# A change to a kernel

A Trainium2 kernel in Tile. Each change is traced through the code before it is run; then its result is given, and at the end why.

## The inputs

From the reference program:

~~~python
D_MODEL = 1024
BATCH = 1
SEQ = 512
DEPTH = 1
CHUNK = 64
GMLP_BLOCK = 128
GMLP_WIDTH = D_MODEL
GMLP_GROUPS = 8
GMLP_GROUP_DIM = GMLP_WIDTH // GMLP_GROUPS
MLSTM_HEADS = 4
MLSTM_HEAD_DIM = 256
MLSTM_WIDTH = MLSTM_HEADS * MLSTM_HEAD_DIM
CONV_K = 4
FFN_DIM = 4 * D_MODEL
EPS = 1e-6
OFF_U = 0
OFF_V = OFF_U + GMLP_WIDTH
OFF_Q = OFF_V + GMLP_WIDTH
OFF_K = OFF_Q + MLSTM_WIDTH
OFF_MV = OFF_K + MLSTM_WIDTH
OFF_O = OFF_MV + MLSTM_WIDTH
OFF_I = OFF_O + MLSTM_WIDTH
OFF_F = OFF_I + MLSTM_HEADS
OFF_GA = OFF_F + MLSTM_HEADS
OFF_GB = OFF_GA + D_MODEL
IN_COLS = OFF_GB + D_MODEL
kernel_name = "hybrid_gmlp_mlstm_adaln_block"
_first_inputs = setup_inputs
_narrow_inputs = setup_inputs
~~~

The reference program's inputs, by name, type and shape:

~~~text
x: float32 [1, 512, 1024]
c: float32 [1, 1024]
w_ada: float32 [1, 1024, 6144]
b_ada: float32 [1, 6144]
norm1_g: float32 [1, 1024]
w_in: float32 [1, 1024, 8200]
conv_w: float32 [1, 4, 2048]
conv_b: float32 [1, 2048]
mlstm_gate_b: float32 [1, 2, 4]
gmlp_ln_g: float32 [1, 1024]
gmlp_ln_b: float32 [1, 1024]
gmlp_ws: float32 [1, 8, 128, 128]
gmlp_bs: float32 [1, 8, 128]
mlstm_hn_g: float32 [1, 1024]
w_out: float32 [1, 1024, 1024]
norm2_g: float32 [1, 1024]
w_ff1: float32 [1, 1024, 4096]
w_ff2: float32 [1, 4096, 1024]
final_g: float32 [1024]
~~~

## The kernel

This version passes the check below. Parts that the changes do not touch are left out, as marked.

~~~python
from contextlib import ExitStack
import concourse.bass as bass
import concourse.tile as tile
from concourse import mybir
from concourse.masks import make_identity
from concourse._compat import with_exitstack
F32 = mybir.dt.float32
F32R = mybir.dt.float32r
BF16 = mybir.dt.bfloat16
AF = mybir.ActivationFunctionType
ALU = mybir.AluOpType
MS = {mybir.EngineType.PE, mybir.EngineType.DVE, mybir.EngineType.Activation, mybir.EngineType.Pool}
PSUM = bass.MemoryType.PSUM
P = 128
D = 1024
T = 512
KT = D // P
TB = T // P
H = 4
DH = 256
FF = 4096
EPS = 1e-6
NEG = -1e30
C_U, C_V, C_Q, C_K, C_MV, C_O, C_I, C_F, C_GA, C_GB = (
    0, 1024, 2048, 3072, 4096, 5120, 6144, 6148, 6152, 7176)
V_C = 0
# ... lines 27 to 32 left out
V_CB = 56
V_CW = 72
V_GBS = 136
V_GI = 144
V_GF = 145
NV = 146
ROW_PAD = 480
WSLOT = 1152
WAT = 12
@with_exitstack
def block_kernel(ctx, tc, vecs_d, rows_d, ws_d, x_d, w_ada, w_in, w_out, w_ff1, w_ff2, out_d):
    nc = tc.nc
    act, dve, pool, pe, sp = nc.scalar, nc.vector, nc.gpsimd, nc.tensor, nc.sync
    const = ctx.enter_context(tc.tile_pool(name="const", bufs=1))
    raws = ctx.enter_context(tc.tile_pool(name="raws", bufs=3))
    wpool = ctx.enter_context(tc.tile_pool(name="wpool", bufs=3))
    psum = ctx.enter_context(tc.tile_pool(name="psum", bufs=8, space=PSUM))
    def bank(nm):
        return psum.tile([P, 512], F32, tag="ps", name=nm)
    vecs = const.tile([P, NV], F32, name="vecs")
    ident = const.tile([P, P], F32, name="ident")
    make_identity(nc, ident)
    ones = const.tile([P, P], F32, name="ones")
    pool.memset(ones, 1.0)
    ones_b = const.tile([P, 2], BF16, name="ones_b")
    pool.memset(ones_b, 1.0)
    ones_r = const.tile([P, P], F32R, name="ones_r")
    dve.tensor_copy(out=ones_r, in_=ones)
    mhalf = const.tile([P, TB], F32, name="mhalf")
    pool.memset(mhalf, -0.5)
    def rsq(o, i):
        pool.tensor_scalar(out=o, in0=i, scalar1=EPS, scalar2=None, op0=ALU.add)
        pool.tensor_tensor(out=o, in0=o, in1=mhalf[:, 0:o.shape[-1]], op=ALU.pow)
    hs = const.tile([P, TB, H], F32, name="hs")
    ss2 = const.tile([P, TB], F32, name="ss2")
    rs2 = const.tile([P, TB], F32, name="rs2")
    const.tile([P, ROW_PAD // 4], F32, name="row_pad")
    a2 = const.tile([P, KT], F32, name="a2")
    b2 = const.tile([P, KT], F32, name="b2")
    bg = []
    def wtile(tg, nm, kk, n, at=0):
        slot = wpool.tile([P, WSLOT], F32R, tag=tg, name=nm)
        return slot[:, at:at + kk * n].rearrange("p (k c) -> p k c", k=kk)
    def load_split(src, kk, n, nm):
        raw = raws.tile([P, kk, n], F32, tag="raw", name="raw_" + nm)
        sp.dma_start(out=raw, in_=src.rearrange("(k p) c -> p k c", p=P))
        wh, wl = wtile("wh", "wh_" + nm, kk, n), wtile("wl", "wl_" + nm, kk, n)
        act.copy(out=wh, in_=raw)
        dve.tensor_sub(out=wl, in0=raw, in1=wh.bitcast(F32))
        if bg:
            bg.pop(0)()
        return wh, wl
    class Stream:
        def __init__(self, pieces, ahead):
            self.todo, self.done, self.ahead = list(pieces), [], ahead
        def prefetch(self, n):
            while self.todo and len(self.done) < n:
                self.done.append(load_split(*self.todo.pop(0)))
        def next(self):
            self.prefetch(self.ahead + 1)
            return self.done.pop(0)
    def pieces(w, col, n, nm):
        return [(w[k * P:(k + 2) * P, col:col + n], 2, n, f"{nm}{k}") for k in range(0, KT, 2)]
    def mm3(out, ah, al, bh, bl, start, stop):
        pe.matmul(out, lhsT=ah, rhs=bh, start=start, stop=False)
        pe.matmul(out, lhsT=ah, rhs=bl, start=False, stop=False)
        pe.matmul(out, lhsT=al, rhs=bh, start=False, stop=stop)
    xpool = ctx.enter_context(tc.tile_pool(name="xpool", bufs=1))
    yb = xpool.tile([P, TB, D], F32, name="yb")
    win = ExitStack()
    xnp = win.enter_context(tc.tile_pool(name="xnp", bufs=1))
    xh = [xnp.tile([P, T], F32R, name=f"xh{k}") for k in range(KT)]
    xl = [xnp.tile([P, T], F32R, name=f"xl{k}") for k in range(KT)]
    def block_fm(stream, nf, rh, rl, nm):
        banks = [bank(f"{nm}b{f}") for f in range(nf)]
        for k0 in range(0, KT, 2):
            wh, wl = stream.next()
            for f in range(nf):
                fs = slice(f * P, (f + 1) * P)
                for kk in range(2):
                    k = k0 + kk
                    mm3(banks[f], wh[:, kk, fs], wl[:, kk, fs], rh[k], rl[k], k == 0, k == KT - 1)
        stream.prefetch(stream.ahead)
        return banks
    def block_tm(stream, lh, ll, nm):
        banks = [bank(f"{nm}b{t}") for t in range(TB)]
        for k0 in range(0, KT, 2):
            wh, wl = stream.next()
            for t in range(TB):
                tsl = slice(t * P, (t + 1) * P)
                for kk in range(2):
                    k = k0 + kk
                    mm3(banks[t], lh[k][:, tsl], ll[k][:, tsl], wh[:, kk], wl[:, kk], k == 0, k == KT - 1)
        stream.prefetch(stream.ahead)
        return banks
    gpe = win.enter_context(tc.tile_pool(name="gates", bufs=1))
    li = gpe.tile([H, T], F32, name="li")
    lf = gpe.tile([H, T], F32, name="lf")
    glo = gpe.tile([64, T], F32, name="glo")
    st = ExitStack()
    stp = st.enter_context(tc.tile_pool(name="start", bufs=1, side="right"))
    araw = st.enter_context(tc.tile_pool(name="araw", bufs=8, side="right"))
    xs = [stp.tile([P, T], F32, name=f"xs{k}") for k in range(KT)]
    xt_banks = [bank(f"xt{k}") for k in range(KT - 1)]
    ss = stp.tile([P, TB], F32, name="ss")
    rs = stp.tile([P, TB], F32, name="rs")
    A1 = stp.tile([P, KT], F32, name="A1")
    B1 = stp.tile([P, KT], F32, name="B1")
    wg = stp.tile([P, KT, 8], F32, name="wg")
    wgs = stp.tile([P, KT, P], F32R, name="wgs")
    pool.memset(wgs.bitcast(F32), 0.0)
    CH = [(k, 1) for k in range(KT)]
    NC = len(CH)
    WARM = (9, 2, 4)
    DIRECT = [(4, 5, 6, 7)] + [()] * (NC - 1)
    NA = [1] + [2] * (NC - 1)
    AHEAD = 5
    ada_raw, w_raw, w_hl = {}, {}, {}
    def load_ada(c):
        k0, nk = CH[c]
        n = nk * P
        ada_raw[c] = []
        for kp in range(4):
            raw = araw.tile([P, 2, 2, n], F32, tag="araw", name=f"ar{c}{kp}")
            src = w_ada[kp * 256:(kp + 1) * 256, 0:2 * D].rearrange("(k p) (v c) -> p k v c", p=P, v=2)
            for kk in range(2):
                sp.dma_start(out=raw[:, kk], in_=src[:, kk, :, k0 * P:k0 * P + n])
            ada_raw[c].append(raw)
    def load_w(c, which):
        k0, nk = CH[c]
        col, n = ((C_Q, 512), (C_K, 256))[which]
        raw = stp.tile([P, nk, n], F32, tag="wraw", name=f"raw_s{c}{which}", bufs=5)
        sp.dma_start(out=raw, in_=w_in[k0 * P:(k0 + nk) * P, col:col + n].rearrange("(k p) c -> p k c", p=P))
        w_raw[(c, which)] = raw
    def s_tile(raw, c, which, nm):
        if which == 0:
            return wtile(nm, f"{nm}_s{c}0", *raw.shape[1:])
        return stp.tile(list(raw.shape), F32R, tag=nm + "1", name=f"{nm}_s{c}1", bufs=2)
    def round_w(c, which):
        raw = w_raw[(c, which)]
        wh = s_tile(raw, c, which, "wh")
        act.copy(out=wh, in_=raw)
        w_hl[(c, which)] = [wh]
    def sub_w(c, which):
        raw, wh = w_raw[(c, which)], w_hl[(c, which)][0]
        wl = s_tile(raw, c, which, "wl")
        dve.tensor_sub(out=wl, in0=raw, in1=wh.bitcast(F32))
        w_hl[(c, which)].append(wl)
    accs = {}
    def ada_rows(c, ks_):
# ... lines 183 to 185 left out
        if c not in accs:
            accs[c] = [stp.tile([P, 2, n], F32, tag=f"acc{q}", name=f"acc{c}{q}", bufs=2) for q in range(NA[c])]
# ... lines 188 to 195 left out
    cps = {}
    def sums(c, terms, first=True, last=True):
        nk = CH[c][1]
        if first:
            cps[c] = bank(f"cp{c}")
        todo = [(tile_, rhs, vi, f) for tile_, rhs in terms for vi in range(2) for f in range(nk)]
        for q, (tile_, rhs, vi, f) in enumerate(todo):
            o = nk * vi + f
            pe.matmul(cps[c][:, o:o + 1], lhsT=tile_[:, vi, f * P:(f + 1) * P], rhs=rhs, start=first and q == 0,
                      stop=last and q == len(todo) - 1)
    def raw_terms(c, ks_):
        return [(ada_raw[c][k // 2][:, k % 2], c_act[:, k:k + 1]) for k in ks_]
    def acc_terms(c):
        return [(acc, ones[:, 0:1]) for acc in accs[c]]
    def col_sums(c):
        sums(c, raw_terms(c, DIRECT[c]) + acc_terms(c))
    def scale_shift(c):
        k0, nk = CH[c]
        cp = cps[c]
        ks = slice(k0, k0 + nk)
        t1 = stp.tile([P, 2], F32, tag="t1", name=f"t1{c}", bufs=2)
        dve.scalar_tensor_tensor(out=t1[:, 0:nk], in0=cp[:, nk:2 * nk], scalar=1.0,
                                 in1=vecs[:, V_BSC1 + k0:V_BSC1 + k0 + nk], op0=ALU.add, op1=ALU.add)
        dve.tensor_add(out=B1[:, ks], in0=cp[:, 0:nk], in1=vecs[:, V_BSH1 + k0:V_BSH1 + k0 + nk])
        dve.tensor_mul(out=A1[:, ks], in0=t1[:, 0:nk], in1=vecs[:, V_N1 + k0:V_N1 + k0 + nk])
    def modulated(c):
        ks = range(CH[c][0], sum(CH[c]))
        for dst in (xh, xs):
            for k in ks:
                act.activation(dst[k], xt_banks[0] if k == 0 else xs[k], AF.Identity, scale=A1[:, k:k + 1],
                               bias=B1[:, k:k + 1])
    def low_x(k):
        dve.tensor_sub(out=xl[k], in0=xs[k], in1=xh[k].bitcast(F32))
    def mm_w(c, which, passes=range(3)):
        k0, nk = CH[c]
        wh, wl = w_hl[(c, which)]
        banks = qk_banks[4 * which:4 + 2 * which]
        for ps_ in passes:
            wx, xx = ((wh, xh), (wl, xh), (wh, xl))[ps_]
            for kk in range(nk):
                k = k0 + kk
                for f, bk in enumerate(banks):
                    pe.matmul(bk, lhsT=wx[:, kk, f * P:(f + 1) * P], rhs=xx[k], start=k == 0 and ps_ == 0,
                              stop=k == KT - 1 and ps_ == 2)
    def mm_gates(c):
        k0, nk = CH[c]
        for k in range(k0, k0 + nk):
            pe.matmul(g_bank, lhsT=wgs[:, k], rhs=xh[k], start=k == 0, stop=False)
            pe.matmul(g_bank, lhsT=wgs[:, k], rhs=xl[k], start=False, stop=k == KT - 1)
    xts = []
    for t in range(TB):
        xt = stp.tile([P, D], F32, tag="xt", name=f"xt_{t}", bufs=4)
        sp.dma_start(out=xt, in_=x_d[t * P:(t + 1) * P, :])
# ... lines 249 to 254 left out
    sp.dma_start(out=wg, in_=w_in[:, C_I:C_I + 8].rearrange("(k p) c -> p k c", p=P))
# ... lines 256 to 259 left out
    epsc = stp.tile([P, 1], F32, name="epsc")
    pool.memset(epsc, EPS)
    def gate_weights():
        for j in range(2):
            s0, d0, d1 = slice(4 * j, 4 * j + 4), slice(32 * j, 32 * j + 4), slice(64 + 32 * j, 68 + 32 * j)
            dve.tensor_copy(out=wgs[:, :, d0], in_=wg[:, :, s0])
            dve.tensor_sub(out=wgs[:, :, d1], in0=wg[:, :, s0], in1=wgs[:, :, d0].bitcast(F32))
    def transpose_x(t, k):
        pe.transpose(out=xt_banks[k][:, t * P:(t + 1) * P], in_=xts[t][:, k * P:(k + 1) * P], identity=ident)
    c_act = const.tile([P, KT], F32, name="c_act")
    with tc.manual_schedule(engines=MS):
        def warm(out, n):
            for _ in range(n):
                pe.matmul(out, lhsT=wgs[:, 0], rhs=wgs[:, 0:4].rearrange("p k c -> p (k c)")[:, 0:out.shape[-1]],
                          start=True, stop=True)
        warm(xt_banks[6], WARM[0])
        act.activation(c_act[:, 0:1], epsc, AF.Silu)
        for t in range(TB):
            sq = stp.tile([P, D], F32, tag="sq", name=f"sq_{t}", bufs=2)
# ... lines 279 to 297 left out
        act.copy(out=xs[2], in_=xt_banks[2])
# ... lines 299 to 309 left out
        act.copy(out=xs[3], in_=xt_banks[3])
# ... lines 311 to 314 left out
        act.copy(out=xs[4], in_=xt_banks[4])
        round_w(1, 0)
        act.copy(out=xs[5], in_=xt_banks[5])
        act.copy(out=xs[6], in_=xt_banks[6])
        round_w(1, 1)
        act.copy(out=xs[7], in_=xt_banks[7])
# ... lines 321 to 325 left out
        def rows_to(c, n):
            if c < NC:
                ada_rows(c, range(done[c], n))
                done[c] = n
# ... lines 330 to 356 left out
    ap_ = att.enter_context(tc.tile_pool(name="attn", bufs=1))
    gp = att.enter_context(tc.tile_pool(name="gatep", bufs=1, side="right"))
    qT, kT = [None] * 8, [None] * 8
    sel = gp.tile([32 + H, H, P], F32R, name="sel")
    mxr = gp.tile([32 + H, T], F32R, name="mxr")
# ... lines 362 to 365 left out
    for col, nm in ((C_GB, "gb0"), (C_O + 512, "o1"), (C_GB + 512, "gb1"), (C_V, "v0"),
                    (C_V + 512, "v1"), (C_U, "u0"), (C_U + 512, "u1"), (C_GA, "ga0"), (C_GA + 512, "ga1")):
        plan += pieces(w_in, col, 512, nm)
    NWO = 3
# ... lines 370 to 372 left out
    def evac_qk(ps_, dst, f, ch, nm, acc=None):
        if acc is None:
            acc = ap_.tile([P, T], F32, tag="cv", name="cv" + nm, bufs=3)
# ... lines 376 to 382 left out
        h_ = ap_.tile([P, T], F32R, tag=nm[0] + "h", name=nm + "h", bufs=5)
        l_ = ap_.tile([P, T], F32R, tag=nm[0] + "l", name=nm + "l", bufs=5)
        act.copy(out=h_, in_=acc)
        pool.tensor_sub(out=l_, in0=acc, in1=h_.bitcast(F32))
        dst[f] = (h_, l_)
    def gates_out():
        act.copy(out=glo, in_=g_bank[64:128, :])
        dve.scalar_tensor_tensor(out=li, in0=g_bank[0:4, :], scalar=vecs[0:4, V_GI:V_GI + 1], in1=glo[0:4, :],
                                 op0=ALU.add, op1=ALU.add)
        dve.scalar_tensor_tensor(out=lf, in0=g_bank[32:36, :], scalar=vecs[32:36, V_GF:V_GF + 1], in1=glo[32:36, :],
                                 op0=ALU.add, op1=ALU.add)
    def scratch(q):
        return yb[:, q // 2, (q % 2) * 512:(q % 2 + 1) * 512]
# ... lines 396 to 401 left out
    def weights(h):
        nb = bank(f"nm{h}")
        pe.matmul(nb, lhsT=sel[:, h, :], rhs=mxr, start=True, stop=True)
        w = ap_.tile([P, 10, P], F32, tag="wts", name=f"wts{h}", bufs=2)
        dg = ap_.tile([P, TB, P], F32, tag="cv", name=f"dg{h}", bufs=3)
# ... lines 407 to 419 left out
    def evac_v(banks, pr):
        h_ = ap_.tile([P, TB, 2, 258], F32R, tag="vh", name=f"vh{pr}")
        l_ = ap_.tile([P, TB, 2, 258], F32R, tag="vl", name=f"vl{pr}")
        pool.memset(h_[:, :, :, 256:258].bitcast(F32), 1.0)
        pool.memset(l_[:, :, :, 256:258].bitcast(F32), 0.0)
        for t in range(TB):
            src = banks[t].rearrange("p (h d) -> p h d", h=2)
            act.copy(out=h_[:, t, :, 0:256], in_=src)
            dve.tensor_sub(out=l_[:, t, :, 0:256], in0=src, in1=h_[:, t, :, 0:256].bitcast(F32))
        return h_, l_
    def scores(h):
        w, offs = weights(h)
        phs, pls = [], []
        for j in range(TB):
# ... lines 434 to 440 left out
            pt = ap_.tile([P, T], F32, tag="pt", name=f"pt{h}{j}", bufs=2)
# ... lines 442 to 444 left out
            ph = ap_.tile([P, n_], F32R, tag=f"ph{j}", name=f"ph{h}{j}", bufs=2)
            pl = ap_.tile([P, n_], F32R, tag=f"pl{j}", name=f"pl{h}{j}", bufs=2)
# ... lines 447 to 451 left out
    def attend(h, vh_, vl_, phs, pls, hn):
        hh = h % 2
        den = ap_.tile([P, TB], F32, tag="den", name=f"den{h}", bufs=2)
        stt = ap_.tile([P, TB, 6], F32, tag="bns", name=f"bns{h}", bufs=2)
        mv = ap_.tile([P, TB, 2], F32, tag="mv", name=f"mv{h}", bufs=2)
# ... lines 457 to 468 left out
        t2 = ap_.tile([P, TB], F32, tag="t2", name=f"t2{h}", bufs=2)
# ... lines 470 to 477 left out
    def sig_o(bk, half, t, pl_):
        so = pl_.tile([P, 512], F32, tag="cv" if half else "so", name=f"so{half}{t}", bufs=3 if half else 4)
        act.activation(so, bk, AF.Sigmoid)
        return so
    def evac_o(sos, half):
        for t in range(TB):
            so = sos(t)
            for hh in range(2):
                h = 2 * half + hh
                ysl = yb[:, t, h * DH:(h + 1) * DH]
                dve.scalar_tensor_tensor(out=ysl, in0=ysl, scalar=hs[:, t, h:h + 1],
                                         in1=so[:, hh * DH:(hh + 1) * DH], op0=ALU.mult, op1=ALU.mult)
    def evac_gb(banks, half, pl_):
        for t in range(TB):
            so = pl_.tile([P, 512], F32, tag="cv", name=f"sgb{half}{t}", bufs=3)
            act.activation(so, banks[t], AF.Sigmoid)
            ysl = yb[:, t, half * 512:(half + 1) * 512]
            dve.tensor_mul(out=ysl, in0=ysl, in1=so)
    hn = ap_.tile([P, D], F32, name="hn")
    sp.dma_start(out=hn, in_=rows_d[0].partition_broadcast(P))
# ... lines 498 to 513 left out
    mu = gp.tile([H, TB + 1], F32, name="mu")
# ... lines 515 to 522 left out
    for i in range(1, TB):
        fr = gp.tile([H, i * P], F32, name=f"fr{i}")
# ... lines 525 to 549 left out
    acols = ap_.tile([P, n], F32, name="acols")
    dve.tensor_copy(out=acols, in_=cols_ps[:, 0:n])
    enm = ap_.tile([P, TB, H], F32, name="enm")
    act.activation(enm.rearrange("p i h -> p (i h)"), cols_ps[:, n:n + TB * H], AF.Exp, scale=-1.0)
    causal = ap_.tile([P, P], F32, name="causal")
# ... lines 555 to 581 left out
    g_ = gm.enter_context(tc.tile_pool(name="gmlp", bufs=1))
    rowp = ctx.enter_context(tc.tile_pool(name="rowp", bufs=1, side="right"))
    mhs = ExitStack()
    mp = mhs.enter_context(tc.tile_pool(name="mhp", bufs=1, side="right"))
    ads = ExitStack()
    pp = ads.enter_context(tc.tile_pool(name="adap", bufs=1, side="right"))
    def ada_acc(base, nm):
        acc = pp.tile([P, D], F32, tag="acc", name="acc" + nm, bufs=2)
        def piece(k):
            raw = pp.tile([P, D], F32, tag="araw", name=f"ar{nm}{k}", bufs=3)
            sp.dma_start(out=raw, in_=w_ada[k * P:(k + 1) * P, base:base + D])
            if k == 0:
                dve.tensor_scalar(out=acc, in0=raw, scalar1=c_act[:, 0:1], scalar2=None, op0=ALU.mult)
            else:
                dve.scalar_tensor_tensor(out=acc, in0=raw, scalar=c_act[:, k:k + 1], in1=acc,
                                         op0=ALU.mult, op1=ALU.add)
        bg.extend([(lambda k=k: piece(k)) for k in range(KT)])
        return acc
    def flush():
        while bg:
            bg.pop(0)()
    def ada_row(acc, brow, nm):
        flush()
        row = rowp.tile([P, D], F32, name="row" + nm)
        sp.dma_start(out=row, in_=brow.partition_broadcast(P))
        ah = pp.tile([P, D], F32R, tag="ah", name="ah" + nm)
        act.copy(out=ah, in_=acc)
        al = pp.tile([P, D], F32R, tag="al", name="al" + nm)
        dve.tensor_sub(out=al, in0=acc, in1=ah.bitcast(F32))
        for hf in range(2):
# ... lines 612 to 617 left out
    def col_parts(acc, nm):
        flush()
        parts = []
        for q in range(3):
            b_ = pp.tile([P, D], BF16, name=f"ab{nm}{q}", tag=f"ab{q}", bufs=1)
            act.copy(out=b_, in_=acc)
            if q < 2:
                dve.tensor_sub(out=acc, in0=acc, in1=b_)
            parts.append(b_)
        return parts
    def ada_col(parts, nm):
        pb = bank(f"col{nm}")
        for k in range(KT):
            for q in range(3):
                pe.matmul(pb[:, k:k + 1], lhsT=parts[q][:, k * P:(k + 1) * P], rhs=ones_b[:, 0:1],
                          start=q == 0, stop=q == 2)
        return pb
    vg = [mp.tile([P, D], F32, tag="mv", name=f"vg{t}", bufs=8) for t in range(TB)]
    acc_g1 = ada_acc(2 * D, "g1")
    ug = [g_.tile([P, D], F32, name=f"ug{t}") for t in range(TB)]
    lng = g_.tile([P, D], F32, name="lng")
    lnb = g_.tile([P, D], F32, name="lnb")
    sp.dma_start(out=lng, in_=rows_d[1].partition_broadcast(P))
    sp.dma_start(out=lnb, in_=rows_d[2].partition_broadcast(P))
    ws = g_.tile([P, 8, P], F32, name="ws")
    sp.dma_start(out=ws, in_=ws_d)
    pool.memset(ws[64:128, :, 0:64], 0.0)
    gst = g_.tile([P, TB, 2, 6], F32, name="gst")
    gmv = g_.tile([P, TB, 2], F32, name="gmv")
    grs = g_.tile([P, TB], F32, name="grs")
    for half in range(2):
        cs = slice(half * 512, (half + 1) * 512)
# ... lines 650 to 657 left out
        cs = slice(half * 512, (half + 1) * 512)
# ... lines 659 to 680 left out
    for half in range(2):
        cs = slice(half * 512, (half + 1) * 512)
        b = block_tm(ws_in, xh, xl, f"ga{half}")
        for t in range(TB):
            so = g_.tile([P, 512], F32, tag="sg", name=f"sga{half}{t}", bufs=3)
# ... lines 686 to 688 left out
        for k in range(4 * half, 4 * half + 4):
# ... lines 690 to 692 left out
            hl = mp.tile([P, 2, T], F32R, tag="mv", name=f"mhl{k}", bufs=8)
# ... lines 694 to 699 left out
    LAST = 4
    ff = ExitStack()
    fp = ff.enter_context(tc.tile_pool(name="ffp", bufs=1))
    xr = yb
    for t in range(TB):
        sp.dma_start(out=xr[:, t, :], in_=x_d[t * P:(t + 1) * P, :])
    acc_g2 = ada_acc(5 * D, "g2")
    def pair_banks(nm, pr):
        return [[bank(f"{nm}{t}{hf}") for hf in range(2)] for t in (2 * pr, 2 * pr + 1)]
    def halves(src, nm):
        hl = []
        for q in range(2):
            h_ = fp.tile([P, 512], F32R, tag="hT", name=f"{nm}h{q}", bufs=32)
            l_ = fp.tile([P, 512], F32R, tag="hT", name=f"{nm}l{q}", bufs=32)
            act.copy(out=h_, in_=src[q])
            dve.tensor_sub(out=l_, in0=src[q], in1=h_.bitcast(F32))
            hl.append((h_, l_))
        return hl
    def load_wo(k):
        if k < NWO:
            wh, wl = ws_in.next()
            return [(wh[:, 0, hf * 512:(hf + 1) * 512], wl[:, 0, hf * 512:(hf + 1) * 512]) for hf in range(2)]
        raw = raws.tile([P, D], F32, tag="raw", name=f"raw_wo{k}")
        sp.dma_start(out=raw, in_=w_out[k * P:(k + 1) * P, :])
        if bg:
            bg.pop(0)()
        return halves([raw[:, 0:512], raw[:, 512:1024]], f"wo{k}")
    def mm_wo(t, k, banks):
        for hf in range(2):
            mm3(banks[hf], mh[k][:, blk[t]], ml[k][:, blk[t]], *wo[k][hf], k == 0, k == KT - 1)
# ... lines 730 to 743 left out
    def resid_norm(t, banks):
        for hf in range(2):
            cs = slice(hf * 512, (hf + 1) * 512)
            tmp = fp.tile([P, 512], F32, tag="tmp", name=f"rt{hf}{t}", bufs=2)
            dve.tensor_mul(out=tmp, in0=banks[hf], in1=g1[:, cs])
            dve.tensor_add(out=xr[:, t, cs], in0=xr[:, t, cs], in1=tmp)
        sc = fp.tile([P, D], F32, tag="sc", name=f"sc2{t}", bufs=2)
        act.activation(sc, xr[:, t, :], AF.Square, scale=1.0 / 32.0, accum_out=ss2[:, t:t + 1])
        rsq(rs2[:, t:t + 1], ss2[:, t:t + 1])
        dve.tensor_scalar(out=sc, in0=xr[:, t, :], scalar1=rs2[:, t:t + 1], scalar2=None, op0=ALU.mult)
        return sc
# ... lines 755 to 765 left out
    x2p = x2s.enter_context(tc.tile_pool(name="x2p", bufs=1, side="right"))
    def tr_banks(pr):
        return [bank(f"tr{pr}{q}") for q in range(4)]
    def transpose_n(t, sc, trb):
        for k in range(KT):
            o = (k % 2) * 256 + (t % 2) * P
            pe.transpose(out=trb[k // 2][:, o:o + P], in_=sc[:, k * P:(k + 1) * P], identity=ident)
    def ring(nm, dt=F32, shape=(2, 256)):
        return fp.tile([P] + list(shape), dt, tag="hT", name=nm, bufs=32)
    xn, x2 = {}, {}
    def mod_n(pr, trb):
        for kp in range(4):
            v = xn[pr, kp] = ring(f"xn{pr}{kp}")
            for kk in range(2):
                k = 2 * kp + kk
                act.activation(v[:, kk], trb[kp][:, kk * 256:(kk + 1) * 256], AF.Identity, scale=a2[:, k:k + 1],
                               bias=b2[:, k:k + 1])
            if pr == 1 and kp < 2:
                h_, l_ = ring(f"x2h{pr}{kp}", F32R), ring(f"x2l{pr}{kp}", F32R)
            else:
                h_ = x2p.tile([P, 2, 256], F32R, name=f"x2h{pr}{kp}")
                l_ = x2p.tile([P, 2, 256], F32R, name=f"x2l{pr}{kp}")
            dve.tensor_copy(out=h_, in_=v)
            dve.tensor_sub(out=l_, in0=v, in1=h_.bitcast(F32))
            x2[pr, kp] = (h_, l_)
    def half_op(pr, kh):
        return lambda kt: tuple(v[:, kt % 2] for v in x2[pr, 2 * kh + kt // 2])
# ... lines 793 to 798 left out
    for k0 in range(0, KT, 2):
        raw = raws.tile([P, 2, 512], F32, tag="raw", name=f"raw_f10{k0}")
        sp.dma_start(out=raw, in_=w_ff1[k0 * P:(k0 + 2) * P, 0:512].rearrange("(k p) c -> p k c", p=P))
        f10 += halves([raw[:, 0], raw[:, 1]], f"f10{k0}")
    for k in range(KT):
        mm_wo(3, k, wobB[1])
    scB.append(resid_norm(3, wobB[1]))
    trB = tr_banks(1)
    fb = [[bank(f"f10b{pr}{nh}") for nh in range(2)] for pr in range(2)]
    def block0(pr, k):
        xh_, xl_ = half_op(pr, k // 4)(k % 4)
        for f in range(4):
            fs = slice(f * P, (f + 1) * P)
            o = fb[pr][f // 2][:, (f % 2) * 256:(f % 2 + 1) * 256]
            mm3(o, f10[k][0][:, fs], f10[k][1][:, fs], xh_, xl_, k == 0 and f % 2 == 0, k == KT - 1 and f % 2 == 1)
    hq = {}
    def quad(n, kh, nh):
        pl_, tg, bf = (x2p, "q", 3) if nh else (raws, "raw", 3)
        raw = pl_.tile([P, 4, 256], F32, tag=tg, name=f"B{n}{kh}{nh}", bufs=bf)
        c0 = n * 512 + nh * 256
        sp.dma_start(out=raw, in_=w_ff1[kh * 512:(kh + 1) * 512, c0:c0 + 256].rearrange("(k p) c -> p k c", p=P))
        return raw
    def op_split(src, nm):
        wh, wl = wtile("wh", "wh_" + nm, 4, 256, WAT), wtile("wl", "wl_" + nm, 4, 256, WAT)
        act.copy(out=wh, in_=src)
        dve.tensor_sub(out=wl, in0=src, in1=wh.bitcast(F32))
        return wh, wl
    NB = FF // 512
    quads = {}
    def load_quads(n, kh):
        if n < NB:
            for nh in range(2):
                quads[n, kh, nh] = quad(n, kh, nh)
    def operands():
        for n in range(1, NB):
# ... lines 834 to 838 left out
            t1 = fp.tile([P, 4, 256], F32, tag="sc", name=f"T1{n}", bufs=2)
            dve.tensor_sub(out=t1, in0=b12, in1=b11)
            t2 = fp.tile([P, 4, 256], F32, tag="sc", name=f"T2{n}", bufs=2)
# ... lines 842 to 854 left out
    def prefetch_op(m):
        while len(opq) < m:
            o = next(ops_, None)
            if o is None:
                return
            opq.append(o)
    for k in range(KT):
        block0(0, k)
# ... lines 863 to 869 left out
    def relu2(dst, src):
        act.activation(dst, src, AF.Relu)
        act.activation(dst, dst, AF.Square)
# ... lines 873 to 876 left out
    for kp in range(2):
        a11, a12, a21, a22 = xn[0, kp], xn[0, kp + 2], xn[1, kp], xn[1, kp + 2]
        for nm, op, dst, i0, i1 in (("S1", dve.tensor_add, a22, a21, a22), ("S3", dve.tensor_sub, a21, a11, a21),
                                    ("S2", dve.tensor_sub, a11, a22, a11), ("S4", dve.tensor_sub, a12, a12, a11)):
            op(out=dst, in0=i0, in1=i1)
            hl = mp.tile([P, 2, 2, 256], F32R, tag="mv", name=f"{nm}hl{kp}", bufs=8)
            act.copy(out=hl[:, 0], in_=dst)
            dve.tensor_sub(out=hl[:, 1], in0=dst, in1=hl[:, 0].bitcast(F32))
            sx[nm, kp] = hl
# ... lines 886 to 889 left out
    def sum_op(nm):
        return lambda kt: tuple(sx[nm, kt // 2][:, q, kt % 2] for q in range(2))
    def product(xop, nm):
        prefetch_op(3)
        wh, wl = opq.pop(0)
        bk = bank(nm)
        for kt in range(4):
            xh_, xl_ = xop(kt)
            for f in range(2):
                fs = slice(f * P, (f + 1) * P)
                mm3(bk[:, f * 256:(f + 1) * 256], wh[:, kt, fs], wl[:, kt, fs], xh_, xl_, kt == 0 and f == 0,
                    kt == 3 and f == 1)
        prefetch_op(2)
        return bk.rearrange("p (f t) -> p f t", f=2)
    GROUPS = "WWWWWW"
    def minus_a21(n):
        if GROUPS[n:n + 1] == "W":
            dve.tensor_sub(out=hq[n, 0, 1], in0=hq[n, 0, 0], in1=hq[n, 0, 1])
    minus_a21(0)
    for n in range(1, NB):
# ... lines 910 to 912 left out
        c11, c12, c21, c22 = c[0, 0], c[1, 0], c[0, 1], c[1, 1]
        act.copy(out=c11, in_=product(half_op(0, 0), f"P1{n}"))
        dve.tensor_add(out=c12, in0=c11, in1=product(sum_op("S2"), f"P6{n}"))
        dve.tensor_add(out=c11, in0=c11, in1=product(half_op(0, 1), f"P2{n}"))
# ... lines 917 to 927 left out
    NF = len(GROUPS)
    NK = FF // P
    KF = 4 * NF
    def later(kind, pas):
        return {("W", 0): ("P1", "P2", "P7", "P3"), ("W", 1): ("P5", "P6", "P4"),
                ("S", 0): ("P2", "P3", "P2", "P3"), ("S", 1): ("P4", "E", "P4", "E")}[kind, pas]
    class Feed:
        def __init__(self, cols, order, make, ahead):
            self.todo = [(n, kh, cols[kh]) for n in order for kh in range(2)]
            self.make, self.have = make, []
            for _ in range(ahead):
                self.more()
        def more(self):
            if self.todo:
                n, kh, (jh, nm) = self.todo.pop(0)
                raw = self.make(f"{nm}{n}{len(self.todo)}")
                r0 = n * 512 + kh_rows[nm] * 256
                sp.dma_start(out=raw, in_=w_ff2[r0:r0 + 256, jh * 512:(jh + 1) * 512].rearrange("(k p) c -> p k c", p=P))
                self.have.append(raw)
        def get(self):
            return self.have.pop(0)
    kh_rows = {"F11": 0, "F21": 1, "F12": 0, "F22": 1}
    order = list(range(NF)) * 2
    left = Feed({0: (0, "F11"), 1: (0, "F21")}, order,
                lambda nm: raws.tile([P, 2, 512], F32, tag="raw", name=nm), 3)
    right = Feed({0: (1, "F12"), 1: (1, "F22")}, order,
                 lambda nm: pass_pool[0].tile([P, 2, 512], F32, tag="q2", name=nm, bufs=4), 0)
    pass_pool = []
    count = [0, 0]
    def w_pair(src, feed=None):
        i = count[0]
        count[0] += 1
        if i % 5 < 3:
            wh, wl = wtile("wh", f"wh_g{i}", 2, 512), wtile("wl", f"wl_g{i}", 2, 512)
        else:
            wh, wl = (pass_pool[0].tile([P, 2, 512], F32R, tag="wx" + q, name=f"w{q}_x{i}", bufs=2) for q in "hl")
        act.copy(out=wh, in_=src)
        dve.tensor_sub(out=wl, in0=src, in1=wh.bitcast(F32))
        if feed:
            feed.more()
        return wh, wl
    def hs_tile(q):
        return hsp.tile([P, 2, 256], F32R, tag="hs" + q, name=f"hs{q}{count[1]}", bufs=6)
    def hl(src):
        i = count[1]
        count[1] += 1
        if i < 2:
            both = fp.tile([P, 2, 2, 256], F32R, tag="sc", name=f"hs0{i}", bufs=2)
            h_, l_ = both[:, 0], both[:, 1]
        else:
            h_, l_ = hs_tile("h"), hs_tile("l")
        act.copy(out=h_, in_=src)
        pool.tensor_sub(out=l_, in0=src, in1=h_.bitcast(F32))
        return h_, l_
    def passes():
        for n in range(2):
            for nh in range(2):
                yield hl(hq[n, nh, 0]), w_pair(left.get(), left)
        for pas in range(2):
            for n, kind in enumerate(GROUPS):
                a11, a12, a21, a22 = hq[n, 0, 0], hq[n, 1, 0], hq[n, 0, 1], hq[n, 1, 1]
                if kind == "W" and pas == 0:
                    if n > 1:
                        yield hl(a11), w_pair(left.get(), left)
                        yield hl(a12), w_pair(left.get(), left)
                    b12, b22 = right.get(), right.get()
                    dve.tensor_sub(out=b12, in0=b22, in1=b12)
                    yield hl(a21), w_pair(b12, right)
                    dve.tensor_sub(out=a21, in0=a22, in1=a21)
                    dve.tensor_sub(out=a12, in0=a12, in1=a21)
                    dve.tensor_add(out=a11, in0=a21, in1=a11)
                    yield hl(a12), w_pair(b22, right)
                elif kind == "W":
                    b11, b12 = left.get(), right.get()
                    dve.tensor_sub(out=b12, in0=b12, in1=b11)
                    left.more()
                    yield hl(a11), w_pair(b12)
                    b22 = right.get()
                    dve.tensor_sub(out=b22, in0=b22, in1=b12)
                    right.more()
                    yield hl(a21), w_pair(b22)
                    b21 = left.get()
                    dve.tensor_sub(out=b21, in0=b21, in1=b22)
                    right.more()
                    yield hl(a22), w_pair(b21, left)
                else:
                    for a_ in ((a11, a12), (a21, a22))[pas]:
                        x_ = hl(a_)
                        yield x_, w_pair(left.get(), left)
                        yield x_, w_pair(right.get(), right)
    plan_ = [(0, key) for key in ("P1", "P2") * 2 + ("P7", "P3") * 2]
    plan_ += [(0, key) for kind in GROUPS[2:] for key in later(kind, 0)]
    plan_ += [(1, key) for kind in GROUPS for key in later(kind, 1)]
    gen = passes()
    ready = []
    def prefetch_step(m):
        while len(ready) < m:
            s_ = next(gen, None)
            if s_ is None:
                return
            ready.append(s_)
    prefetch_step(2)
    x2s.close()
    mhs.close()
    hsp = ff.enter_context(tc.tile_pool(name="hsp", bufs=1, side="right"))
    fing = hsp.tile([P, D], F32, name="fing")
    ps_stack = ExitStack()
    pass_pool.append(ps_stack.enter_context(tc.tile_pool(name="passes", bufs=1, side="right")))
    for _ in range(4):
        right.more()
    ws_ff = Stream([(w_ff2[k * P:(k + 1) * P, :], 1, D, f"f2{k}") for k in range(KF, NK - LAST)], 2)
    hsq = {}
    def hs_pair(kp):
        for th in range(2):
            hsq[kp, th] = hl(hq[kp // 2, kp % 2, th])
    acc_b, res = {}, {}
    def rtile(nm, t):
        res[nm, t] = hsp.tile([P, 512], F32, name=f"r{nm}{t}")
        return res[nm, t]
    def gated(nm, t, row, hf):
        cs = slice(hf * 512, (hf + 1) * 512)
        r_ = res[nm, t]
        dve.tensor_mul(out=r_, in0=r_, in1=g2[:, cs])
        dve.tensor_add(out=xr[:, row, cs], in0=xr[:, row, cs], in1=r_)
    def after(key):
        for t in range(2):
            b_ = acc_b.get((key, t))
            if key == "P1":
                act.copy(out=rtile("1", t), in_=b_)
            elif key == "P7":
                dve.tensor_add(out=rtile("7", t), in0=res["1", t], in1=b_)
            elif key == "P3":
                dve.tensor_add(out=rtile("3", t), in0=res["1", t], in1=b_)
            elif key == "P2":
                dve.tensor_add(out=res["1", t], in0=res["1", t], in1=b_)
            elif key == "P5":
                dve.tensor_add(out=res["3", t], in0=res["3", t], in1=b_)
                dve.tensor_add(out=rtile("5", t), in0=res["7", t], in1=b_)
            elif key == "P6":
                for nm in ("3", "7", "5"):
                    dve.tensor_add(out=res[nm, t], in0=res[nm, t], in1=b_)
    last_of = {key: max(i for i, p_ in enumerate(plan_) if p_[1] == key) for _, key in plan_}
    end0 = max(i for i, p_ in enumerate(plan_) if p_[0] == 0)
    jobs = {}
    for i_, keys in ((last_of["P7"] + 2, ("P1", "P7")), (end0 + 2, ("P3", "P2")),
                     (last_of["P5"] + 1, ("P5",)), (last_of["P6"] + 1, ("P6",))):
        jobs.setdefault(i_, []).extend(keys)
    NS = len(plan_)
    for i, (pas, key) in enumerate(plan_):
        prefetch_step(5)
        (h_, l_), (wh, wl) = ready.pop(0)
        first = (key, 0) not in acc_b
        for t in range(2):
            if first:
                acc_b[key, t] = bank(f"g{key}{t}")
            ts_ = slice(t * P, (t + 1) * P)
            for j in range(2):
                mm3(acc_b[key, t], h_[:, j, ts_], l_[:, j, ts_], wh[:, j], wl[:, j], first and j == 0,
                    i == last_of[key] and j == 1 and key != "P4")
        for key_ in jobs.get(i, ()):
            after(key_)
        if i == end0:
            sp.dma_start(out=fing, in_=rows_d[5].partition_broadcast(P))
        if NS - i <= 4:
            ws_ff.prefetch(max(0, 4 - (NS - i)))
        if i == NS - 2:
            hs_pair(KF // 2)
    ps_stack.close()
    lwp = ff.enter_context(tc.tile_pool(name="lwp", bufs=1, side="right"))
    o_banks = [[bank(f"ob{t}{hf}") for hf in range(2)] for t in range(2)]
    o_banks += [[acc_b["P4", t], bank(f"obr{t}")] for t in range(2)]
    late = [(nm, t, row + t, hf) for nm, row, hf in (("1", 0, 0), ("3", 0, 1), ("7", 2, 0), ("5", 2, 1)) for t in range(2)]
    def ff2_piece(k, last=False):
        if last:
            raw = raws.tile([P, 1, D], F32, tag="raw", name=f"raw_f2{k}")
            sp.dma_start(out=raw[:, 0, :], in_=w_ff2[k * P:(k + 1) * P, :])
            wh = lwp.tile([P, 1, D], F32R, tag="lwh", name=f"wh_f2{k}", bufs=LAST)
            wl = lwp.tile([P, 1, D], F32R, tag="lwl", name=f"wl_f2{k}", bufs=LAST)
            act.copy(out=wh, in_=raw)
            dve.tensor_sub(out=wl, in0=raw, in1=wh.bitcast(F32))
        else:
            wh, wl = ws_ff.next()
        if k % 2 == 0 and k > KF:
            hs_pair(k // 2)
        return wh, wl
    def mm_f2(k, t, hf, wh, wl, stop):
        cs = slice(hf * 512, (hf + 1) * 512)
        h_, l_ = (v[:, k % 2, (t % 2) * P:(t % 2 + 1) * P] for v in hsq[k // 2, t // 2])
        mm3(o_banks[t][hf], h_, l_, wh[:, 0, cs], wl[:, 0, cs], k == KF and (t < 2 or hf == 1), stop)
    for k in range(KF, NK - LAST):
        wh, wl = ff2_piece(k)
        for t in range(TB):
            for hf in range(2):
                mm_f2(k, t, hf, wh, wl, False)
        for _ in range(2):
            if late:
                gated(*late.pop(0))
    pcs = [ff2_piece(k, True) for k in range(NK - LAST, NK)]
    ss3 = fp.tile([P, TB, 3], F32, name="ss3")
    rs3 = fp.tile([P, TB], F32, name="rs3")
    def mm_last(o, t, cs, start):
        for p_, (wh, wl) in enumerate(pcs):
            k_ = NK - LAST + p_
            h_, l_ = (v[:, k_ % 2, (t % 2) * P:(t % 2 + 1) * P] for v in hsq[k_ // 2, t // 2])
            mm3(o, h_, l_, wh[:, 0, cs], wl[:, 0, cs], start and p_ == 0, p_ == LAST - 1)
    def add_out(o, t, cs, nm):
        n = cs.stop - cs.start
        tmp = fp.tile([P, 512], F32, tag="tmp", name="ot" + nm, bufs=2)
        dve.tensor_mul(out=tmp[:, 0:n], in0=o, in1=g2[:, cs])
        dve.tensor_add(out=xr[:, t, cs], in0=xr[:, t, cs], in1=tmp[:, 0:n])
    def square(sc, t, cs, q):
        act.activation(sc[:, cs], xr[:, t, cs], AF.Square, scale=1.0 / 32.0, accum_out=ss3[:, t, q:q + 1])
    def scaled(t, cs, nm):
        n = cs.stop - cs.start
        z = fp.tile([P, 512], F32, tag="hT", name="z" + nm, bufs=32)
        dve.tensor_mul(out=z[:, 0:n], in0=xr[:, t, cs], in1=fing[:, cs])
        return z[:, 0:n]
    def root(t):
        pool.tensor_tensor(out=rs3[:, t:t + 1], in0=rs3[:, t:t + 1], in1=mhalf[:, 0:1], op=ALU.pow)
    def ss_sum(t):
        dve.scalar_tensor_tensor(out=rs3[:, t:t + 1], in0=ss3[:, t, 0:1], scalar=EPS, in1=ss3[:, t, 1:2],
                                 op0=ALU.add, op1=ALU.add)
    lo_, hi_ = slice(0, 512), slice(512, D)
    for t in range(TB - 1):
        sc = fp.tile([P, D], F32, tag="sc", name=f"sc3{t}", bufs=2)
        zs = []
        for hf, cs in enumerate((lo_, hi_)):
            mm_last(o_banks[t][hf], t, cs, False)
            add_out(o_banks[t][hf], t, cs, f"{hf}{t}")
            square(sc, t, cs, hf)
            if hf == 1:
                ss_sum(t)
            zs.append(scaled(t, cs, f"{hf}{t}"))
        root(t)
        for z, cs in zip(zs, (lo_, hi_)):
            act.activation(xr[:, t, cs], z, AF.Copy, scale=rs3[:, t:t + 1])
            sp.dma_start(out=out_d[t * P:(t + 1) * P, cs], in_=xr[:, t, cs])
    t = TB - 1
    c2, c3 = slice(512, 768), slice(768, D)
    sc = fp.tile([P, D], F32, tag="sc", name=f"sc3{t}", bufs=2)
    mm_last(o_banks[t][0], t, lo_, False)
    add_out(o_banks[t][0], t, lo_, "l0")
    square(sc, t, lo_, 0)
    mm_last(o_banks[t][1][:, 0:256], t, c2, False)
    o_end = bank("obe")
    mm_last(o_end[:, 0:256], t, c3, True)
    add_out(o_banks[t][1], t, hi_, "l1")
    square(sc, t, c2, 1)
    ss_sum(t)
    add_out(o_end[:, 0:256], t, c3, "l2")
    square(sc, t, c3, 2)
    z = fp.tile([P, 512], F32, tag="hT", name="zl", bufs=32)
    dve.tensor_mul(out=z[:, 0:256], in0=xr[:, t, c2], in1=fing[:, c2])
    dve.tensor_add(out=rs3[:, t:t + 1], in0=rs3[:, t:t + 1], in1=ss3[:, t, 2:3])
    root(t)
    dve.tensor_mul(out=z[:, 256:512], in0=xr[:, t, c3], in1=fing[:, c3])
    dve.scalar_tensor_tensor(out=xr[:, t, lo_], in0=xr[:, t, lo_], scalar=rs3[:, t:t + 1], in1=fing[:, lo_],
                             op0=ALU.mult, op1=ALU.mult)
    sp.dma_start(out=out_d[t * P:(t + 1) * P, lo_], in_=xr[:, t, lo_])
    act.activation(xr[:, t, hi_], z, AF.Copy, scale=rs3[:, t:t + 1])
    sp.dma_start(out=out_d[t * P:(t + 1) * P, hi_], in_=xr[:, t, hi_])
    ff.close()
def kernel(x, c, w_ada, b_ada, norm1_g, w_in, conv_w, conv_b, mlstm_gate_b, gmlp_ln_g, gmlp_ln_b, gmlp_ws, gmlp_bs,
           mlstm_hn_g, w_out, norm2_g, w_ff1, w_ff2, final_g):
    import numpy as np
    import concourse.bacc as bacc
    from concourse.bass_utils import run_bass_kernel_spmd
    A = lambda v: np.ascontiguousarray(np.asarray(v))
    def fcol(v):
        return A(v).reshape(-1, P).T
# ... lines 1198 to 1214 left out
    arrays = {
# ... lines 1216 to 1222 left out
        "in_w_ff1": A(w_ff1)[0],
        "in_w_ff2": A(w_ff2)[0],
    }
    nc = bacc.Bacc("TRN2", target_bir_lowering=False, num_devices=1, dynamic_dma_scratch_size=2048)
    aps = [nc.dram_tensor(n, list(a.shape), F32, kind="ExternalInput").ap() for n, a in arrays.items()]
    out = nc.dram_tensor("out", [T, D], F32, kind="ExternalOutput").ap()
# ... lines 1229 to 1233 left out
~~~

## The check

Each version is built for the chip and then run in the instruction-level simulator with its race detector on. The run must end, and the outputs must be finite and agree with the reference within bounds. A version can fail by a data race, a semaphore race, a deadlock, NaN or inf, wrong values, a read of memory that it has not written, or a refusal by the build. The simulator fills memory that was never written with NaN and refuses most reads of bytes that still belong to an earlier tile. Tile gives a tile its slot at its first write; tiles of one tag take their slots in the order in which the code first writes them, while other ready work may be reordered; a deadlock over slots is found when the kernel is built.

## Change 1, to the kernel above

~~~diff
--- before.py
+++ after.py
@@ -901,7 +901,7 @@
                     kt == 3 and f == 1)
         prefetch_op(2)
         return bk.rearrange("p (f t) -> p f t", f=2)
-    GROUPS = "WWWWWW"
+    GROUPS = "WWWWWWW"
     def minus_a21(n):
         if GROUPS[n:n + 1] == "W":
             dve.tensor_sub(out=hq[n, 0, 1], in0=hq[n, 0, 0], in1=hq[n, 0, 1])
@@ -1035,7 +1035,6 @@
     pass_pool.append(ps_stack.enter_context(tc.tile_pool(name="passes", bufs=1, side="right")))
     for _ in range(4):
         right.more()
-    ws_ff = Stream([(w_ff2[k * P:(k + 1) * P, :], 1, D, f"f2{k}") for k in range(KF, NK - LAST)], 2)
     hsq = {}
     def hs_pair(kp):
         for th in range(2):
@@ -1044,11 +1043,16 @@
     def rtile(nm, t):
         res[nm, t] = hsp.tile([P, 512], F32, name=f"r{nm}{t}")
         return res[nm, t]
-    def gated(nm, t, row, hf):
+    def gated(nm, t, row, hf, eng=dve):
         cs = slice(hf * 512, (hf + 1) * 512)
         r_ = res[nm, t]
-        dve.tensor_mul(out=r_, in0=r_, in1=g2[:, cs])
-        dve.tensor_add(out=xr[:, row, cs], in0=xr[:, row, cs], in1=r_)
+        eng.tensor_mul(out=r_, in0=r_, in1=g2[:, cs])
+        eng.tensor_add(out=xr[:, row, cs], in0=xr[:, row, cs], in1=r_)
+    pcs = []
+    def last_piece(k):
+        raw = raws.tile([P, D], F32, tag="raw", name=f"raw_f2{k}")
+        sp.dma_start(out=raw, in_=w_ff2[k * P:(k + 1) * P, :])
+        return halves([raw[:, 0:512], raw[:, 512:1024]], f"f2{k}")
     def after(key):
         for t in range(2):
             b_ = acc_b.get((key, t))
@@ -1088,48 +1092,29 @@
             after(key_)
         if i == end0:
             sp.dma_start(out=fing, in_=rows_d[5].partition_broadcast(P))
-        if NS - i <= 4:
-            ws_ff.prefetch(max(0, 4 - (NS - i)))
-        if i == NS - 2:
-            hs_pair(KF // 2)
+        if NS - 5 <= i < NS - 5 + LAST:
+            pcs.append(last_piece(KF + i - (NS - 5)))
+        if i >= NS - 2:
+            hs_pair(KF // 2 + i - (NS - 2))
+        if i in (end0 + 4, end0 + 6):
+            gated("1", (i - end0) // 2 - 2, (i - end0) // 2 - 2, 0)
     ps_stack.close()
-    lwp = ff.enter_context(tc.tile_pool(name="lwp", bufs=1, side="right"))
     o_banks = [[bank(f"ob{t}{hf}") for hf in range(2)] for t in range(2)]
     o_banks += [[acc_b["P4", t], bank(f"obr{t}")] for t in range(2)]
-    late = [(nm, t, row + t, hf) for nm, row, hf in (("1", 0, 0), ("3", 0, 1), ("7", 2, 0), ("5", 2, 1)) for t in range(2)]
-    def ff2_piece(k, last=False):
-        if last:
-            raw = raws.tile([P, 1, D], F32, tag="raw", name=f"raw_f2{k}")
-            sp.dma_start(out=raw[:, 0, :], in_=w_ff2[k * P:(k + 1) * P, :])
-            wh = lwp.tile([P, 1, D], F32R, tag="lwh", name=f"wh_f2{k}", bufs=LAST)
-            wl = lwp.tile([P, 1, D], F32R, tag="lwl", name=f"wl_f2{k}", bufs=LAST)
-            act.copy(out=wh, in_=raw)
-            dve.tensor_sub(out=wl, in0=raw, in1=wh.bitcast(F32))
-        else:
-            wh, wl = ws_ff.next()
-        if k % 2 == 0 and k > KF:
-            hs_pair(k // 2)
-        return wh, wl
-    def mm_f2(k, t, hf, wh, wl, stop):
-        cs = slice(hf * 512, (hf + 1) * 512)
-        h_, l_ = (v[:, k % 2, (t % 2) * P:(t % 2 + 1) * P] for v in hsq[k // 2, t // 2])
-        mm3(o_banks[t][hf], h_, l_, wh[:, 0, cs], wl[:, 0, cs], k == KF and (t < 2 or hf == 1), stop)
-    for k in range(KF, NK - LAST):
-        wh, wl = ff2_piece(k)
-        for t in range(TB):
-            for hf in range(2):
-                mm_f2(k, t, hf, wh, wl, False)
-        for _ in range(2):
-            if late:
-                gated(*late.pop(0))
-    pcs = [ff2_piece(k, True) for k in range(NK - LAST, NK)]
+    for t in range(2):
+        gated("3", t, t, 1)
+        gated("7", t, 2 + t, 0, pool)
+        gated("5", t, 2 + t, 1, pool)
     ss3 = fp.tile([P, TB, 3], F32, name="ss3")
     rs3 = fp.tile([P, TB], F32, name="rs3")
     def mm_last(o, t, cs, start):
-        for p_, (wh, wl) in enumerate(pcs):
-            k_ = NK - LAST + p_
+        hf, c0 = cs.start // 512, cs.start % 512
+        part = slice(c0, c0 + cs.stop - cs.start)
+        for p_ in range(LAST):
+            k_ = KF + p_
             h_, l_ = (v[:, k_ % 2, (t % 2) * P:(t % 2 + 1) * P] for v in hsq[k_ // 2, t // 2])
-            mm3(o, h_, l_, wh[:, 0, cs], wl[:, 0, cs], start and p_ == 0, p_ == LAST - 1)
+            wh, wl = pcs[p_][hf]
+            mm3(o, h_, l_, wh[:, part], wl[:, part], start and p_ == 0, p_ == LAST - 1)
     def add_out(o, t, cs, nm):
         n = cs.stop - cs.start
         tmp = fp.tile([P, 512], F32, tag="tmp", name="ot" + nm, bufs=2)
@@ -1137,10 +1122,10 @@
         dve.tensor_add(out=xr[:, t, cs], in0=xr[:, t, cs], in1=tmp[:, 0:n])
     def square(sc, t, cs, q):
         act.activation(sc[:, cs], xr[:, t, cs], AF.Square, scale=1.0 / 32.0, accum_out=ss3[:, t, q:q + 1])
-    def scaled(t, cs, nm):
+    def scaled(t, cs, nm, eng):
         n = cs.stop - cs.start
         z = fp.tile([P, 512], F32, tag="hT", name="z" + nm, bufs=32)
-        dve.tensor_mul(out=z[:, 0:n], in0=xr[:, t, cs], in1=fing[:, cs])
+        eng.tensor_mul(out=z[:, 0:n], in0=xr[:, t, cs], in1=fing[:, cs])
         return z[:, 0:n]
     def root(t):
         pool.tensor_tensor(out=rs3[:, t:t + 1], in0=rs3[:, t:t + 1], in1=mhalf[:, 0:1], op=ALU.pow)
@@ -1152,12 +1137,12 @@
         sc = fp.tile([P, D], F32, tag="sc", name=f"sc3{t}", bufs=2)
         zs = []
         for hf, cs in enumerate((lo_, hi_)):
-            mm_last(o_banks[t][hf], t, cs, False)
+            mm_last(o_banks[t][hf], t, cs, t < 2 or hf == 1)
             add_out(o_banks[t][hf], t, cs, f"{hf}{t}")
             square(sc, t, cs, hf)
             if hf == 1:
                 ss_sum(t)
-            zs.append(scaled(t, cs, f"{hf}{t}"))
+            zs.append(scaled(t, cs, f"{hf}{t}", pool if t else dve))
         root(t)
         for z, cs in zip(zs, (lo_, hi_)):
             act.activation(xr[:, t, cs], z, AF.Copy, scale=rs3[:, t:t + 1])
@@ -1168,10 +1153,10 @@
     mm_last(o_banks[t][0], t, lo_, False)
     add_out(o_banks[t][0], t, lo_, "l0")
     square(sc, t, lo_, 0)
-    mm_last(o_banks[t][1][:, 0:256], t, c2, False)
+    mm_last(o_banks[t][1][:, 0:256], t, c2, True)
     o_end = bank("obe")
     mm_last(o_end[:, 0:256], t, c3, True)
-    add_out(o_banks[t][1], t, hi_, "l1")
+    add_out(o_banks[t][1][:, 0:256], t, c2, "l1")
     square(sc, t, c2, 1)
     ss_sum(t)
     add_out(o_end[:, 0:256], t, c3, "l2")
~~~

### Trace

1. Hunks in order.
- `GROUPS` gains a seventh "W": NF=7, KF=28, the plan, both Feeds, `minus_a21(6)`.
- `ws_ff` removed: its `raw`, `wh`, `wl` uses go.
- `gated` takes `eng`; new `pcs`, `last_piece`: tags `raw` (3 slots), `hT` (32 slots).
- Plan loop: four `last_piece`, two `hs_pair` (`hsh`/`hsl`, 6 slots each), two early `gated("1")`.
- `lwp`, `mm_f2` and the k loop removed; six `gated` calls, four on Pool.
- `mm_last` reads `pcs[p_][hf]` through `part`.
- `scaled` takes `eng`.
- New start flags; the `add_out` named `"l1"` narrows to `[:, 0:256]`, `c2`.

2. Counts. KF=28=NK-LAST, so the removed loop `range(KF, NK - LAST)` would be empty. Plan: 8 + 5×4 = 28 steps in pass 0, end0=27; 7×3 = 21 in pass 1; NS=49. last_of: P1 24, P2 25, P7 26, P3 27, P5 46, P6 47, P4 48. Jobs: i=28 (P1, P7), 29 (P3, P2), 47 (P5), 48 (P6). The generator yields 4 + 2 + 2 + 5×4 = 28, then 21, matching the plan. Each Feed holds 28 pieces. Left gets: 4 + 10 + 14 = 28. Right gets: 14 + 14 = 28. Neither runs dry. The last four k tiles, 28 to 31, are block n=7, which no group covers.

3. Does the FF1 loop give group 6 the W form? `minus_a21(n)` tests `GROUPS[n:n + 1]`, now true for n=6 and false for n=7 (empty slice). The rest of that loop, lines 917 to 927, is left out, as is any call for n>0.

4. PSUM tag `ps`, 8 slots. Pass 0 opens P1, P2, P7, P3, two banks each: eight. P5 opens at i=28; its matmuls are traced before `after("P1")`, but that copy depends only on step 24's matmuls, so P1's banks free. P6 (29) takes P7's, P4 (30) takes P3's or P2's. One pair stays free. After the loop first writes go ob00, ob01, ob10, ob11, obr0, obr1, obe, with P5 and P6 released by the jobs at 47 and 48. Live at most: P4 2 + 4 + obr 2 = 8; obe takes ob00's slot after its `add_out`. No cycle forms.

5. Is `res["1"]` final when gated? P1 is copied at 28, read by `after("P7")` at 28 and `after("P3")` at 29, then P2 is added at 29. P5 and P6 touch only "3", "7", "5". The gates fire at i=31: (4)//2-2 = 0, and i=33: 6//2-2 = 1, giving rows 0 and 1, hf 0, as the old `late` list had. All readers of the ungated value precede them.

6. Remaining gates. "3" goes to row t, hf 1; "7" to row 2+t, hf 0; "5" to row 2+t, hf 1: the old mapping, all after `after("P6")`. On Pool the operands are `res` (hsp), `g2`, `xr`. `res` and `xr` are SBUF. The line that makes `g2` is left out; the printed `ada_row` allocates its row in `rowp`, SBUF, and `g2` could not sit in PSUM while pass 0 fills all eight banks. The Trainium skill, "GPSIMD Engine Reference", warns that consecutive Pool instructions are no barrier between cores; the mul and add here are elementwise on partitions 0 to 127, so each core rereads its own 16 partitions. `scaled` on Pool reads `xr` and `fing`, writes `z`, all SBUF.

7. Tag `raw`, three slots: do `last_piece` tiles deadlock with the left Feed? `prefetch_step(5)` at step i generates up to yield i+4. Pass 1 yield 28+3n+r. Left starts pass 1 at piece 14 with 14, 15, 16 issued. For group n: r=0 gets 14+2n and issues 17+2n; r=2 gets 15+2n and issues 18+2n. Piece 27 is issued at n=5, r=0 (yield 43, i=39). At i=44 yield 48 is generated before `last_piece(28)`, so every left piece has its readers traced. Of the four raw_f2 tiles ([P,1024] fp32, 4 KiB, the size of the [P,2,512] pieces), each takes a slot that an earlier raw_f2 tile leaves after its own readers in `halves`, or one that a left piece leaves after its readers. Those readers need `wh`/`wl`/`wx` slots: five in rotation, yield 48's slot is freed by step 43's matmuls. This resolves.

8. Tag `hT`, 32 slots. Four pieces × 4 tiles = 16, 2 KiB each, live to the last `mm_last`. z tiles: 6 + `zl` = 7. Total 23, under 32. Earlier printed users (`wo`, `f10`, `xn`, `x2`) are done after FF1. Where `hq` is allocated is left out. If it sits in `hT`, 8 blocks × 4 = 32 slots are full at FF2's start. Then a12 is dead after pass 0 (7 slots). a11, a21, a22 die as `hl` consumes them, all traced by i=44 (21 slots). `hq[7,*]` holds 4 until `hs_pair`. 16 + 4 = 20 fits either way.

9. Tags `hsh`/`hsl`, six slots. `hs_pair(14)` at i=47 and `hs_pair(15)` at i=48 read `hq[7,0,th]` and `hq[7,1,th]`, making four pairs live to the end. At i=47, after its matmuls, only yield 48's pair is outstanding: 1 + 2 = 3, then 4. The earlier slots are freed by matmuls 43 to 46, which wait on nothing later. `mm_last` indexes `hsq[14..15, t // 2]`, all defined before use.

10. Indices. `last_piece(KF + i - 44)` for i=44..47 gives k=28..31, so `pcs[p_]` is k=28+p_. lo_: hf 0, part 0:512. hi_: hf 1, part 0:512. c2 (512:768): hf 1, part 0:256. c3 (768:1024): hf 1, c0=256, part 256:512. The weight columns agree with `cs`, and the operands are F32R as in `mm_wo`.

11. Start flags. t=0,1: both halves start, fresh banks. t=2: hf 0 continues `acc_b["P4", 0]`, whose group was left without stop (`key != "P4"`); hf 1 starts obr0. t=3: lo_ continues `acc_b["P4", 1]`; c2 starts obr1. The Trainium skill, "PSUM — Partial Sum Buffer", states that a first matmul clears the written-bits of its whole bank. Each started bank holds one group only, and no start lands in a P4 bank, so no partial sum is lost.

12. Is unwritten PSUM read? obr1 now has only columns 0:256 written. The old `add_out(o_banks[t][1], t, hi_)` would have read 256:512; the new line reads `[:, 0:256]` with n=256. c3 comes wholly from `o_end`, started, over k=28..31. Row 3, hi_ total: gated "5" (k 0..27) plus c2 and c3 (k 28..31), each added once. `square` over c2 follows both writes in trace order, which Tile turns into waits.

13. Removed work and space. The removed block held no manual waits. `lwp` (2 × 4 × 4 KiB = 32 KiB) is gone and no tag gains slots, so SBUF use does not grow.

14. Weighing. No fault is certain on the printed lines. Possible ones, in order: a slot deadlock in `hT` through the unseen `hq` allocation, a wrong form for group 6 in the unseen FF1 lines, extra rounding from a seventh W group. The riskiest new access is the read of the half-written obr1, closed by `add_out(o_banks[t][1][:, 0:256], t, c2, "l1")`. The forecast is a pass.

Verdict before the run: it passes the check (chance of passing: 80 in 100).

### Result

The version passed the check. It also gave the right result on a Trainium2 chip.

## Why change 1 passed

A near version read memory that it had not written, or went out of bounds:

~~~text
RuntimeError: Attempt to read data for psum tensor obr1_7493 (id: 229) accessed memory that's potentially conflicting with
  - gP61_7011 (line 51, id: 221)
~~~

From that version to this one:

~~~diff
--- before.py
+++ after.py
@@ -1157,5 +1157,5 @@
     o_end = bank("obe")
     mm_last(o_end[:, 0:256], t, c3, True)
-    add_out(o_banks[t][1], t, hi_, "l1")
+    add_out(o_banks[t][1][:, 0:256], t, c2, "l1")
     square(sc, t, c2, 1)
     ss_sum(t)
~~~

The riskiest place is the last bank of row 3, `o_banks[3][1]`, made by `bank(f"obr{t}")` and so named obr1. Before the change the `mm_f2` loop filled all 512 columns of it, starting at `k == KF`. That protected `add_out(o_banks[t][1], t, hi_, "l1")`: columns 256:512 held the c3 partial sum over k 24 to 27.

The change removes that loop. The only writer left is `mm_last(o_banks[t][1][:, 0:256], t, c2, True)`, which writes 256 columns. The c3 sum over k 28 to 31 goes wholly into `o_end`.

The rule is the check's, and the message shows it at work: most reads of bytes that still belong to an earlier tile are refused. The near version kept the 512-column read. Its message names `obr1_7493` against `gP61_7011`, the P6 accumulator for t=1, the earlier holder of that slot. The line `add_out(o_banks[t][1][:, 0:256], t, c2, "l1")` reads only what was written.

The Trainium skill, "PSUM — Partial Sum Buffer", states that a starting matmul clears written-bits, not data. On a chip the wide read would therefore likely add the stale P6 sum, times `g2`, into columns 768:1024 of the last 128 tokens (not run). The narrowed version was also right on a Trainium2 chip.

The trace in hindsight. Step 12 decided it: obr1 has only columns 0:256 written and the new `add_out` reads only those, the very line in which the near version differs. The message agrees with step 4, since obr1 took a slot freed by P6. Step 3 rested on the left-out FF1 loop lines, step 6 on the unseen line that makes `g2`, and step 8 on the unseen allocation of `hq`. The result settles these doubts: no slot deadlock in `hT`, a right form for group 6, legal Pool operands, and rounding within bounds with a seventh W group.

To carry over. When a change removes the matmuls that filled a whole PSUM bank and leaves a writer of only some columns, compare the column range of every remaining reader of that bank with the range still written. A starting matmul does not clear the other columns; they keep the earlier tile's data.
